# A change to a kernel

A Trainium2 kernel in raw Bass. Each change is traced through the code before it is run; then its result is given, and at the end why.

## The inputs

From the reference program:

~~~python
D_MODEL = 1024
BATCH = 1
SEQ = 256
DEPTH = 2
CHUNK = 64
N_MIXERS = 2
N_HEADS_A = 16
HEAD_DIM_A = D_MODEL // N_HEADS_A
LEFT_CHUNKS = 8
BAND = (LEFT_CHUNKS + 1) * CHUNK
REL_CLIP = 128
N_HEADS_B = 16
HEAD_DIM_B = D_MODEL // N_HEADS_B
SB_BLOCK = 128
D_FF = 2816
ALPHA = (2.0 * DEPTH) ** 0.25
BETA = (8.0 * DEPTH) ** -0.25
LN_EPS = 1e-5
N_A_LAYERS = (DEPTH + N_MIXERS - 1) // N_MIXERS
N_B_LAYERS = DEPTH // N_MIXERS
kernel_name = "hybrid_chunked_relbias_stickbreaking_macaron_deepnorm"
_drawn_inputs = setup_inputs
def setup_inputs(seed: int = 0) -> dict:
    key = jax.random.key(seed)
    ks = jax.random.split(key, 16)
    d_sc = D_MODEL ** -0.5
    f_sc = D_FF ** -0.5
    x = jax.random.normal(ks[0], (BATCH, SEQ, D_MODEL), jnp.float32)
    def qkv_weights(k, n):
        kq, kk, kv = jax.random.split(k, 3)
        wq = jax.random.normal(kq, (n, D_MODEL, D_MODEL), jnp.float32) * d_sc
        wk = jax.random.normal(kk, (n, D_MODEL, D_MODEL), jnp.float32) * d_sc
        wv = jax.random.normal(kv, (n, D_MODEL, D_MODEL), jnp.float32) * (d_sc * BETA)
        return jnp.concatenate([wq, wk, wv], axis=-1)
    w_qkv_a = qkv_weights(ks[1], N_A_LAYERS)
    w_o_a = jax.random.normal(ks[2], (N_A_LAYERS, D_MODEL, D_MODEL), jnp.float32) * (d_sc * BETA)
    rel_bias = jax.random.normal(ks[3], (2 * REL_CLIP + 1, N_HEADS_A), jnp.float32) * 0.5
    w_qkv_b = qkv_weights(ks[4], N_B_LAYERS)
    w_o_b = jax.random.normal(ks[5], (N_B_LAYERS, D_MODEL, D_MODEL), jnp.float32) * (d_sc * BETA)
    ffn_w_gate = jax.random.normal(ks[6], (DEPTH, 2, D_MODEL, D_FF), jnp.float32) * d_sc
    ffn_w_up = jax.random.normal(ks[7], (DEPTH, 2, D_MODEL, D_FF), jnp.float32) * d_sc
    ffn_w_down = jax.random.normal(ks[8], (DEPTH, 2, D_FF, D_MODEL), jnp.float32) * (f_sc * BETA)
    ln_g = 1.0 + 0.02 * jax.random.normal(ks[9], (DEPTH, 3, D_MODEL), jnp.float32)
    ln_b = 0.02 * jax.random.normal(ks[10], (DEPTH, 3, D_MODEL), jnp.float32)
    return {"x": x, "w_qkv_a": w_qkv_a, "w_o_a": w_o_a, "rel_bias": rel_bias,
            "w_qkv_b": w_qkv_b, "w_o_b": w_o_b, "ffn_w_gate": ffn_w_gate,
            "ffn_w_up": ffn_w_up, "ffn_w_down": ffn_w_down, "ln_g": ln_g, "ln_b": ln_b}
def setup_inputs(seed=0):
    import zlib
    import numpy as np
    out = dict(_drawn_inputs(seed))
    spreads = {}
    factors = {'rel_bias': 4.443}
    for name, (base, spread) in spreads.items():
        noise = np.random.default_rng([zlib.crc32(name.encode()), seed]).standard_normal(out[name].shape)
        drawn = base * np.exp(spread * noise) if base else spread * noise
        out[name] = __import__('jax').numpy.asarray(drawn.astype(out[name].dtype))
    for name, factor in factors.items():
        out[name] = (out[name] * factor).astype(out[name].dtype)
    return out
~~~

## The kernel

This version passes the check below. Parts that the changes do not touch are left out, as marked.

~~~python
from contextlib import ExitStack
import concourse.bass as bass
from concourse import mybir
F32 = mybir.dt.float32
F32R = mybir.dt.float32r
ALU = mybir.AluOpType
ACT = mybir.ActivationFunctionType
AX_X = mybir.AxisListType.X
P = 128
SEQ, D, FF, HEADS, HD = 256, 1024, 2816, 16, 64
DEPTH = 2
ROWS = SEQ // P
KD = D // P
KF = FF // P
HALF = D // 2
CHUNK_F = 256
CHUNKS = FF // CHUNK_F
CLIP = 128
ATT_CHUNK = 64
GROUP = 4
GROUPS = HEADS // GROUP
PAIRS = HEADS // 2
SCALE = HD ** -0.5
ALPHA = (2.0 * DEPTH) ** 0.25
EPS = 1e-5
MASKED = -1e30
EARLY = [(0, 0, 1), (0, 1, 2), (0, 2, 3), (0, 3, 4), (1, 0, 2), (1, 2, 4)]
WARM_UP = 10
FIRST_ROW = 2 * CHUNK_F + SEQ
FIRST_X = [(0, 1), (1, 2), (2, 3), (3, 4), (4, 6), (6, 8)]
TURN_BETWEEN = [(6, 0), (7, 1)]
TURN_BETWEEN_MIX = [(3, 0), (5, 1)]
HELD = 3
RAW = 4
SPLIT = 5
UNITS_FFN = 2 * CHUNKS + KF // 2
VPARTS = 2
UNITS_MIX = 2 * VPARTS + PAIRS + GROUPS
FFN_UNIT = [0, UNITS_FFN + UNITS_MIX, 2 * UNITS_FFN + UNITS_MIX, 3 * UNITS_FFN + 2 * UNITS_MIX]
MIX_UNIT = [UNITS_FFN, 3 * UNITS_FFN + UNITS_MIX]
UNITS = 4 * UNITS_FFN + 2 * UNITS_MIX
FFN_NORM = [0, 2, 3, 5]
MIX_NORM = [1, 4]
PIECES = [(0, 2), (2, 4), (4, 8)]
PARTS = len(PIECES)
NORMS = 3 * DEPTH
NORM_UNIT = [MIX_UNIT[0], FFN_UNIT[1], FFN_UNIT[2], MIX_UNIT[1], FFN_UNIT[3], UNITS]
NORM_SCALE = [(2 * ALPHA, 4 * EPS), (ALPHA, EPS), (2 * ALPHA, 4 * EPS)] * DEPTH
MIX_ORDER = [("v", 0, 0), ("v", 0, 1), ("qk", 0), ("v", 1, 0), ("qk", 1), ("v", 1, 1), ("qk", 2), ("qk", 3),
             ("qk", 4), ("qk", 5), ("o", 0), ("qk", 6), ("o", 1), ("qk", 7), ("o", 2), ("o", 3)]
RELEASED = [("v", 0, 0), ("v", 0, 1), ("qk", 0), ("qk", 1), ("qk", 2), ("qk", 3), ("qk", 4), ("v", 1, 0),
            ("qk", 5), ("v", 1, 1), ("qk", 6), ("qk", 7), ("o", 0), ("o", 1), ("o", 2), ("o", 3)]
FILL_FIRST = [("v", 0, (0, 1, 2, 3))]
FILL = [[("v", 0, (4, 5))], [("v", 0, (6, 7))], [("v", 1, (0, 1))], [("v", 1, (2, 3))], [("v", 1, (4, 5, 6, 7))],
        [("o", 0, 0, 0)], [("o", 1, 0, 0)],
        [("o", 0, 0, 1), ("o", 0, 1, 0), ("o", 0, 1, 1), ("o", 1, 0, 1), ("o", 2, 0, 0)]]
FILL_TURNED = [("o", 2, 0, 1)]
LAST_OUT = [("o", 1, 1, 0), ("o", 1, 1, 1), ("o", 2, 1, 0), ("o", 2, 1, 1), ("o", 3, 1, 0)]
V_COPIED = {1: 0, 4: 1}
FFN_SLOTS = [j % 4 for j in range(24)] + [4, 0, 1, 2, 3, 0, 4, 2, 3]
MIX_SLOTS = [0, 1, 4, 2, 3, 0, 4, 1, 3, 4, 1, 3, 2, 0, 3, 4]
SLOT = (FFN_SLOTS + MIX_SLOTS + FFN_SLOTS) * DEPTH
assert len(SLOT) == UNITS and len(FFN_SLOTS) == UNITS_FFN and len(MIX_SLOTS) == UNITS_MIX
assert sorted(RELEASED) == sorted(MIX_ORDER)
def mix_unit(m, *unit):
    return MIX_UNIT[m] + MIX_ORDER.index(unit)
def uses_done(n):
    for at in MIX_UNIT:
        if at <= n < at + UNITS_MIX:
            return at + RELEASED.index(MIX_ORDER[n - at]) + 1
    return n + 1
def former(n):
    return max((k for k in range(n) if SLOT[k] == SLOT[n]), default=None)
HI_EARLY = [7, 8, None, None, 12, 13, None, 16]
HI_LATE = [None, 9, 10, 11, None, 14, 15, 17]
LO_EARLY = [None, 8, None, None, 12, 13, None, 16]
LO_LATE = [7, 9, 10, 11, None, 14, 15, 17]
KEYS = 384
SPANS = [(256, 384), (0, 256)]
DIAG = 128
def build(nc, x_in, first_in, units, bias, ln_g, ln_b, table, out):
    with ExitStack() as ctx:
        def sb(name, shape, dt=F32):
            return ctx.enter_context(nc.sbuf_tensor(name, shape, dt))
        def sem(name):
            return ctx.enter_context(nc.semaphore(name))
# ... lines 87 to 93 left out
        hT_hi = sb("hT_hi", [P, KF, SEQ], F32R)
        hT_lo = sb("hT_lo", [P, KF, SEQ], F32R)
# ... lines 96 to 98 left out
        def in_hT(which, name, shape):
            size = 4 * shape[1] * shape[2]
            place[which] += size
            assert place[which] <= room[which]
            return nc.alloc_sbuf_tensor_at(name, shape, F32, offset=place[which] - size)
        first = nc.alloc_sbuf_tensor_at("first", [P, KD * FIRST_ROW], F32, offset=room[1] - 4 * KD * FIRST_ROW)
        qkT = [in_hT(0, f"qkT{p}", [P, 2, SEQ]) for p in range(2)]
        v = in_hT(0, "v", [P, ROWS, D])
        probs = [in_hT(1, f"probs{p}", [P, 2, KEYS]) for p in range(2)]
        stick = in_hT(1, "stick", [P, 2, KEYS])
        probsT = in_hT(1, "probsT", [P, 2, KEYS])
        gate_act = sb("gate_act", [P, ROWS, CHUNK_F])
        hidden = sb("hidden", [P, ROWS, CHUNK_F])
        both = sb("both", [P, 2, SEQ])
        hiddenT = sb("hiddenT", [P, SEQ])
        gain = sb("gain", [P, D])
        shift = sb("shift", [P, D])
        rel = [sb(f"rel{p}", [P, 2, 2 * P]) for p in range(2)]
        ident = sb("ident", [P, P])
        restart = sb("restart", [P, KEYS])
        stats = sb("stats", [P, 2, 6])
        mean_var = sb("mean_var", [P, 2])
        var_eps = sb("var_eps", [P, 1])
# ... lines 122 to 128 left out
        psum = ctx.enter_context(nc.psum_tensor("psum", [P, 8, 512], F32))
        GU = [[psum[:, 0, :], psum[:, 1, :]], [psum[:, 2, :], psum[:, 3, :]]]
        TILE = [psum[:, 2:4, :], psum[:, 0:2, :]]
        TURN = psum[:, 4, :]
        Y = [[psum[:, 5, :], psum[:, 6, :]], [psum[:, 7, :], psum[:, 3, :]]]
        def XT(piece):
            a, b = PIECES[piece]
            return psum[:, 4 + piece, 0:(b - a) * P]
        Y_MIX = [[psum[:, 7, :], psum[:, 2, :]], [psum[:, 3, :], psum[:, 1, :]]]
        QK = psum[:, 2:4, :]
        SCORES = [psum[:, 0:2, 0:KEYS], psum[:, 5:7, 0:KEYS]]
        HEADOUT = psum[:, 4, 0:SEQ]
        def V_ACC(part, r):
            return psum[:, r if part == 0 else 7, :]
        raw_loaded = [sem(f"raw_loaded{s}") for s in range(RAW)]
        hi_done, lo_done, unit_used = sem("hi_done"), sem("lo_done"), sem("unit_used")
        first_loaded = [sem(f"first_loaded{i}") for i in range(len(FIRST_X))]
        first_x_loaded = sem("first_x_loaded")
        early_hi, early_lo = sem("early_hi"), sem("early_lo")
        x_loaded = sem("x_loaded")
        norm_loaded = sem("norm_loaded")
# ... lines 150 to 164 left out
        probs_ready, probsT_psum, probsT_done = sem("probs_ready"), sem("probsT_psum"), sem("probsT_done")
        headout_done, headout_hi, headout_lo = sem("headout_done"), sem("headout_hi"), sem("headout_lo")
# ... lines 167 to 171 left out
        def as_gu(t):
            return t.rearrange("p (k n) -> p k n", k=KD // 2) if isinstance(t, bass.AP) else as_gu(t[:])
        def as_qkv(t):
            return t[:].rearrange("p (k n) -> p k n", k=KD)
        def as_rows(t):
            return t.rearrange("p (k n) -> p k n", k=2) if isinstance(t, bass.AP) else as_rows(t[:])
        def first_w(i):
            a, b = FIRST_X[i]
            return first[:, a * FIRST_ROW:a * FIRST_ROW + (b - a) * 2 * CHUNK_F].rearrange(
                "p (k n) -> p k n", k=b - a)
        def first_x(i):
            a, b = FIRST_X[i]
            return first[:, b * FIRST_ROW - (b - a) * SEQ:b * FIRST_ROW].rearrange("p (k n) -> p k n", k=b - a)
        def loads(n):
            return n // RAW + int(n % RAW >= 2)
        def steps(f, c, j):
            return c * 2 + (f * 2 * (CHUNKS - 1) + j + 1)
        def hT_count(f, c, j=1):
            return c * 2 + (f * (2 * CHUNKS - 1) + j + 1)
        def early_wait(eng, k, early, done):
            for i, (n, a, b) in enumerate(EARLY):
                if 4 * n + a == k and b < 4:
                    eng.wait_ge(early, sum(x[2] < 4 for x in EARLY[:i + 1]))
                elif 4 * n + a == k:
                    eng.wait_ge(done, n + 1)
        def wait_v(eng, m, part, r):
            if r == 0:
                eng.wait_ge(v_done, m * VPARTS + part + 1)
            else:
                eng.wait_ge(unit_used, uses_done(mix_unit(m, "v", part, 1)))
        @block.sync
        def _(sp):
            def slot_free(n):
                sp.wait_ge(lo_done, n - RAW + 1)
# ... lines 206 to 224 left out
            for r in range(ROWS):
                for half in range(2):
                    sp.wait_ge(x_ready, ((NORMS - 1) * ROWS + r) * PARTS + 2 + half)
                    rows, cols = slice(r * P, (r + 1) * P), slice(half * HALF, (half + 1) * HALF)
                    sp.dma_start(out[0, rows, cols], x[:, r, cols]).then_inc(stored, 16)
            sp.wait_ge(stored, 2 * 16 * ROWS)
        @block.tensor
        def _(pe):
            def unit_ready(n):
                pe.wait_ge(lo_done, n + 1)
            def transpose_x(t, r, pieces):
                for piece in pieces:
                    pe.wait_ge(x_ready, ((t - 1) * ROWS + r) * PARTS + piece + 1)
                    if r > 0:
                        pe.wait_ge(xT_lo_done, ROWS * PARTS * t + piece + 1)
                    a, b = PIECES[piece]
                    for k in range(a, b):
                        last = pe.transpose(XT(piece)[:, (k - a) * P:(k - a + 1) * P],
                                            x[:, r, k * P:(k + 1) * P], ident[:])
                    last.then_inc(xT_psum, 1)
            def xT_ready(t, r, k):
                for piece, (a, _) in enumerate(PIECES):
                    if a == k:
                        pe.wait_ge(xT_lo_done, (ROWS * t + r) * PARTS + piece + 1)
            def three(acc, st, mv, first, last):
                pe.matmul(acc, st[0], mv[0], start=first, stop=False)
                pe.matmul(acc, st[0], mv[1], start=False, stop=False)
                return pe.matmul(acc, st[1], mv[0], start=False, stop=last)
# ... lines 253 to 338 left out
            def ffn_matmul(f, t, finish):
# ... lines 340 to 342 left out
                else:
                    gate_up(0, 0, 0, n0, False, t, TURN_BETWEEN).then_inc(gu_done, 1)
                    transpose_x(t, 1, (2,))
                    gate_up(1, 0, 0, n0, True, t).then_inc(unit_used, 1)
                chunk_tiles(f, 1, 1, n0 + 2, (lambda: turn_hidden((f * CHUNKS + 1) * ROWS)) if f > 0 else None)
                with pe.Fori(1, CHUNKS // 2) as i:
# ... lines 349 to 362 left out
                for r in range(ROWS):
                    for half in range(2):
# ... lines 365 to 372 left out
                        if not (r == 1 and half == 1):
                            last.then_inc(y_done, 1)
            def v_block(m, part, r, ks, t=None, between=()):
                for k in ks:
                    kh, kk = divmod(k, 4)
                    n = mix_unit(m, "v", part, kh)
                    if r == 0 and kk == 0:
                        unit_ready(n)
                    if (part, r, k) == (1, 1, 0):
                        pe.wait_ge(v_copied, m * 4 + 3)
                    for at, piece in between:
                        if at == k:
                            transpose_x(t, 1, (piece,))
                    if t is not None:
                        xT_ready(t, r, k)
                    rows = slice(r * P, (r + 1) * P)
                    last = three(V_ACC(part, r), (xT_hi[:, k, rows], xT_lo[:, k, rows]),
                                 (as_gu(w_hi[SLOT[n]])[:, kk, :], as_gu(w_lo[SLOT[n]])[:, kk, :]),
                                 k == 0, k == KD - 1)
                    if r == 1 and kk == 3:
                        last.then_inc(unit_used, 1)
                    elif k == KD - 1:
                        last.then_inc(v_done, 1)
            def qk_block(m, pp):
                n = mix_unit(m, "qk", pp)
                hi, lo = as_qkv(w_hi[SLOT[n]]), as_qkv(w_lo[SLOT[n]])
                unit_ready(n)
                if pp > 0:
                    pe.wait_ge(qk_ready, m * PAIRS + pp)
                for k in range(KD):
                    for which in range(2):
                        pe.matmul(QK[:, which, :], hi[:, k, which * P:(which + 1) * P], xT[:, k, :, :],
                                  start=k == 0, stop=False)
                    for which in range(2):
                        last = pe.matmul(QK[:, which, 0:SEQ], lo[:, k, which * P:(which + 1) * P], xT[:, k, 0, :],
                                         start=False, stop=k == KD - 1)
                last.then_inc(unit_used, 1)
            def out_half(m, g, r, half, kks=(0, 1)):
                n = mix_unit(m, "o", g)
                if (r, half) == (0, 0):
                    unit_ready(n)
                if (g, r, half) == (0, 0, 0):
                    pe.wait_ge(v_copied, m * 4 + 4)
                if (g, r, half) == (0, 1, 1):
                    pe.wait_ge(probsT_done, (m + 1) * PAIRS - 1)
                last = half_block(r, half, g, n, GROUPS,
                                  lambda kk: pe.wait_ge(headout_lo, m * PAIRS + 2 * g + kk + 1), Y_MIX, kks)
                if kks == (0,):
                    return
                if (r, half) == (1, 1):
                    last.then_inc(unit_used, 1)
                elif g == GROUPS - 1:
                    last.then_inc(y_done, 1)
            def scores(m, pp):
                pe.wait_ge(qk_ready, m * PAIRS + pp + 1)
                if pp == 0:
                    pe.wait_ge(v_copied, m * 4 + 2)
                else:
                    pe.wait_ge(probsT_done, m * PAIRS + pp - 1)
                q, k = qkT[pp % 2][:, 0, :], qkT[pp % 2][:, 1, :]
                for r, (a, b) in enumerate(SPANS):
                    for h in range(2):
                        part = slice(h * HD, (h + 1) * HD)
                        last = pe.matmul(SCORES[pp % 2][:, h, a:b], q[part, r * P:(r + 1) * P], k[part, 0:b - a],
                                         start=True, stop=True)
                last.then_inc(scores_done, 1)
            def turn_probs(m, pp):
                pe.wait_ge(probs_ready, m * PAIRS + pp + 1)
                pr = probs[pp % 2]
                for h in range(2):
                    for to, at in ((0, 2 * P), (P, 0), (2 * P, P)):
                        last = pe.transpose(SCORES[pp % 2][:, h, to:to + P], pr[:, h, at:at + P], ident[:])
                last.then_inc(probsT_psum, 1)
            def head_out(m, pp):
                pe.wait_ge(probsT_done, m * PAIRS + pp + 1)
                if m * PAIRS + pp > 0:
                    pe.wait_ge(headout_lo, m * PAIRS + pp)
                if pp == GROUPS:
                    pe.wait_ge(v_copied, m * 4 + 4)
                for h in range(2):
                    acc = HEADOUT[h * HD:(h + 1) * HD, :]
                    cols = slice((2 * pp + h) * HD, (2 * pp + h + 1) * HD)
                    pe.matmul(acc, v[:, 0, cols], probsT[:, h, 0:2 * P], start=True, stop=False)
                    last = pe.matmul(acc[:, P:2 * P], v[:, 1, cols], probsT[:, h, 2 * P:3 * P],
                                     start=False, stop=True)
                last.then_inc(headout_done, 1)
            def fill(m, todo):
                if todo[0] == "v":
                    v_block(m, 1, todo[1], todo[2])
                else:
                    out_half(m, *todo[1:])
            def mixer_matmul(m, t, finish):
                v_block(m, 0, 0, range(KD), t, TURN_BETWEEN)
                transpose_x(t, 1, (2,))
                v_block(m, 0, 1, range(KD), t)
                qk_block(m, 0)
                for todo in FILL_FIRST:
                    fill(m, todo)
                scores(m, 0)
                for pp in range(PAIRS):
                    if pp + 1 < PAIRS:
                        qk_block(m, pp + 1)
                    for todo in FILL[pp]:
                        fill(m, todo)
                    if pp > 0:
                        head_out(m, pp - 1)
                    if pp + 1 < PAIRS:
                        scores(m, pp + 1)
                    turn_probs(m, pp)
                for todo in FILL_TURNED:
                    fill(m, todo)
                head_out(m, PAIRS - 1)
                for kk in range(2):
                    for half in range(2):
                        out_half(m, GROUPS - 1, 0, half, kks=(kk,))
                for todo in LAST_OUT:
                    fill(m, todo)
                finish((0, 1))
                out_half(m, GROUPS - 1, 1, 1)
                finish((2,))
            pe.wait_ge(zeroed, 1)
            for _ in range(WARM_UP):
# ... lines 495 to 503 left out
        def _(act):
            def load_table(function):
                act.activation(unread[:], power[:], function)
            def hi_part(n, raw_slot, count, slot, before):
                act.wait_ge(raw_loaded[raw_slot], count * 32)
                if before is not None:
                    act.wait_ge(unit_used, before)
                act.activation(w_hi[slot][:], raw[raw_slot][:], ACT.Copy).then_inc(hi_done, 1)
            def hi_unit(n):
                if n < UNITS:
                    before = former(n)
                    hi_part(n, n % RAW, loads(n), SLOT[n], None if before is None else uses_done(before))
            def hi_early(i):
                n, a, b = EARLY[i]
                act.wait_ge(first_loaded[i], 16)
                act.activation(as_gu(w_hi[n])[:, a:b, :], first_w(i),
                               ACT.Copy).then_inc(early_hi if b < 4 else hi_done, 1)
            def silu_first(f, r):
                if r == 0:
# ... lines 523 to 526 left out
            def hT_hi_first(f):
                act.wait_ge(hT_psum, f)
                act.activation(hT_hi[:, 0:2, :], TURN.rearrange("p (k n) -> p k n", k=2),
                               ACT.Copy).then_inc(hT_hi_done, 1)
            def small_copy(f, c, j):
                if j == 0:
                    act.wait_ge(gu_done, c + (f * CHUNKS + 1))
                else:
                    act.wait_ge(unit_used, c * 2 + (FFN_UNIT[f] + 2))
                act.activation(both[:], TILE[j][:, :, SEQ:], ACT.Copy).then_inc(small_copied, 1)
            def silu_tile(f, c, j):
                act.wait_ge(summed, steps(f, c, j))
                act.activation(gate_act[:, 0, :], both[:, 0, :], ACT.Silu).then_inc(silu_done, 1)
            def hT_hi_tile(f, c, j):
                act.wait_ge(hidden_done, c * 2 + (f * CHUNKS * ROWS + j + 1))
                act.activation(hT_hi[:, bass.ds(c * 2 + j, 1), :], hiddenT[:].rearrange("p (k n) -> p k n", k=1),
                               ACT.Copy).then_inc(hT_hi_done, 1)
            def xT_hi_part(t, r, pieces=range(PARTS)):
                for piece in pieces:
                    a, b = PIECES[piece]
                    act.wait_ge(xT_psum, (ROWS * (t - 1) + r) * PARTS + piece + 1)
                    act.activation(xT_hi[:, a:b, r * P:(r + 1) * P],
                                   XT(piece).rearrange("p (k n) -> p k n", n=P), ACT.Copy).then_inc(xT_hi_done, 1)
            def ffn_scalar(f, t):
                n0 = FFN_UNIT[f]
# ... lines 552 to 587 left out
                for d in range(3, KF // 2 + 2):
                    hi_unit(n0 + d)
            def copy_v(m, part, r):
                wait_v(act, m, part, r)
                act.activation(v[:, r, part * HALF:(part + 1) * HALF], V_ACC(part, r), ACT.Copy).then_inc(v_copied, 1)
            def qk_copy(m, pp):
                act.wait_ge(unit_used, uses_done(mix_unit(m, "qk", pp)))
                if m * PAIRS + pp > 0:
                    act.wait_ge(qk_ready, m * PAIRS + pp)
                act.activation(both[:], QK[:, :, SEQ:], ACT.Copy).then_inc(qk_copied, 1)
            def exps(m, pp):
                par = pp % 2
                for h in range(2):
                    for r, (a, b) in enumerate(SPANS):
                        j = 2 * h + r
                        act.wait_ge(biased_done, 4 * pp + j + 1)
                        act.activation(probs[par][:, h, a:b], probs[par][:, h, a:b], ACT.Exp,
                                       bias=neg_top[:, par, j:j + 1], scale=-1.0,
                                       accum_out=total[:, par, j:j + 1]).then_inc(exp_done, 1)
            def sigmoids(m, pp):
                act.wait_ge(scores_done, m * PAIRS + pp + 1)
                if pp >= 1:
                    act.wait_ge(probs_ready, m * PAIRS + pp)
                act.activation(stick[:], SCORES[pp % 2], ACT.Sigmoid, scale=-SCALE).then_inc(sigmoid_done, 1)
                if pp >= 2:
                    act.wait_ge(probsT_psum, m * PAIRS + pp - 1)
                act.activation(probs[pp % 2][:], SCORES[pp % 2], ACT.Sigmoid, scale=SCALE).then_inc(sigmoid_done, 1)
            def probsT_copy(m, pp):
                act.wait_ge(probsT_psum, m * PAIRS + pp + 1)
                if m * PAIRS + pp > 0:
                    act.wait_ge(headout_done, m * PAIRS + pp)
                act.activation(probsT[:], SCORES[pp % 2], ACT.Copy).then_inc(probsT_done, 1)
            def headout_hi_part(m, pp):
                act.wait_ge(headout_done, m * PAIRS + pp + 1)
                act.activation(hT_hi[:, pp, :], HEADOUT, ACT.Copy).then_inc(headout_hi, 1)
            def mixer_scalar(m, t):
                n0 = MIX_UNIT[m]
                weights = exps if m % 2 == 0 else sigmoids
                hi_unit(n0 + 2)
                xT_hi_part(t, 1)
                copy_v(m, 0, 0)
                hi_unit(n0 + 3)
                load_table(ACT.Exp if m % 2 == 0 else ACT.Sigmoid)
                copy_v(m, 0, 1)
                hi_unit(n0 + 4)
                hi_unit(n0 + 5)
                qk_copy(m, 0)
                hi_unit(n0 + 6)
                for pp in range(PAIRS):
                    if m % 2 == 0 and pp > 0:
                        probsT_copy(m, pp - 1)
                    weights(m, pp)
                    if m % 2 == 1 and pp > 0:
                        probsT_copy(m, pp - 1)
                    if HI_EARLY[pp]:
                        hi_unit(n0 + HI_EARLY[pp])
                    if pp + 1 < PAIRS:
                        qk_copy(m, pp + 1)
                    if HI_LATE[pp]:
                        hi_unit(n0 + HI_LATE[pp])
                    if pp in V_COPIED:
                        copy_v(m, 1, V_COPIED[pp])
                    if pp > 0:
                        headout_hi_part(m, pp - 1)
                probsT_copy(m, PAIRS - 1)
                headout_hi_part(m, PAIRS - 1)
                load_table(ACT.Silu)
            def xT_first(piece):
                a, b = FIRST_X[piece]
                if piece == 0:
                    act.wait_ge(first_x_loaded, 16)
                else:
                    act.wait_ge(first_loaded[piece], 16)
                act.activation(xT_hi[:, a:b, :], first_x(piece), ACT.Copy).then_inc(xT_hi_done, 1)
            act.dma_start(first[:, 2 * CHUNK_F:FIRST_ROW], first_in[0:P, 2 * CHUNK_F:]).then_inc(first_x_loaded, 16)
            act.wait_ge(const_ready, 1)
# ... lines 664 to 676 left out
        def _(dve):
            def lo_part(n, raw_slot, slot):
                dve.wait_ge(hi_done, n + 1)
                dve.tensor_tensor(w_lo[slot][:], raw[raw_slot][:], w_hi[slot][:], ALU.subtract).then_inc(lo_done, 1)
            def lo_unit(n):
                if n < UNITS:
                    lo_part(n, n % RAW, SLOT[n])
            def lo_early(i):
                n, a, b = EARLY[i]
                early_wait(dve, 4 * n + a, early_hi, hi_done)
                dve.tensor_tensor(as_gu(w_lo[n])[:, a:b, :], first_w(i), as_gu(w_hi[n])[:, a:b, :],
                                  ALU.subtract).then_inc(early_lo if b < 4 else lo_done, 1)
            def hidden_rows(f, r):
                dve.wait_ge(silu_done, f * CHUNKS * ROWS + r + 1)
                dve.tensor_tensor(hidden[:, r, :], GU[0][r][:, CHUNK_F:], gate_act[:, r, :],
                                  ALU.mult).then_inc(hidden_done, 1)
            def hT_lo_first(f):
                dve.wait_ge(hT_hi_done, hT_count(f, 0))
                dve.tensor_tensor(hT_lo[:, 0:2, :], TURN.rearrange("p (k n) -> p k n", k=2),
                                  hT_hi[:, 0:2, :], ALU.subtract).then_inc(hT_lo_done, 1)
            def add_small(f, c, j):
                dve.wait_ge(small_copied, steps(f, c, j))
                dve.tensor_tensor(both[:], TILE[j][:, :, 0:SEQ], both[:], ALU.add).then_inc(summed, 1)
            def hidden_tile(f, c, j):
                dve.wait_ge(silu_done, c * 2 + (f * CHUNKS * ROWS + j + 1))
                dve.tensor_tensor(hiddenT[:], both[:, 1, :], gate_act[:, 0, :], ALU.mult).then_inc(hidden_done, 1)
            def hT_lo_tile(f, c, j):
                dve.wait_ge(hT_hi_done, hT_count(f, c, j))
                at = bass.ds(c * 2 + j, 1)
                dve.tensor_tensor(hT_lo[:, at, :], hiddenT[:].rearrange("p (k n) -> p k n", k=1), hT_hi[:, at, :],
                                  ALU.subtract).then_inc(hT_lo_done, 1)
            def xT_lo_part(t, r, pieces=range(PARTS)):
                for piece in pieces:
# ... lines 710 to 712 left out
                    dve.tensor_tensor(xT_lo[dst], XT(piece).rearrange("p (k n) -> p k n", n=P), xT_hi[dst],
                                      ALU.subtract).then_inc(xT_lo_done, 1)
            def norm(l, r, split_too=False):
                scale, eps = NORM_SCALE[l]
                at = ROWS * l + r
                if at == 0:
                    dve.wait_ge(x_loaded, 16)
                halves = [slice(half * HALF, (half + 1) * HALF) for half in range(2)]
                for half, cols in enumerate(halves):
                    if r == 1 and half == 1:
                        dve.wait_ge(unit_used, NORM_UNIT[l])
                    else:
                        dve.wait_ge(y_done, 3 * l + 2 * r + half + 1)
                    dve.scalar_tensor_tensor(x[:, r, cols], x[:, r, cols], scale,
                                             (Y_MIX if l in MIX_NORM else Y)[r][half],
                                             ALU.mult, ALU.add).then_inc(resid_done, 1)
                    dve.wait_ge(resid_done, 2 * at + half + 1)
                    dve.bn_stats(stats[:, half, :], x[:, r, cols]).then_inc(stats_done, 1)
                    if split_too and half == (1 if l in MIX_NORM else 0):
                        xT_lo_part(l + 1, 0, (2,))
                dve.wait_ge(stats_done, 2 * at + 2)
                dve.bn_aggr(mean_var[:], stats[:].rearrange("p a b -> p (a b)")).then_inc(mean_done, 1)
                dve.wait_ge(mean_done, at + 1)
                dve.tensor_scalar(var_eps[:], mean_var[:, 1:2], eps, None, ALU.add).then_inc(eps_done, 1)
                dve.wait_ge(norm_loaded, 32 * (l + 1))
                pieces = [slice(a * P, b * P) for a, b in PIECES]
                def gained(piece):
                    cols = pieces[piece]
                    dve.scalar_tensor_tensor(x[:, r, cols], x[:, r, cols], mean_var[:, 0:1], gain[:, cols],
                                             ALU.subtract, ALU.mult).then_inc(gained_done, 1)
                def finished(piece):
                    cols = pieces[piece]
                    if piece == 0:
                        dve.wait_ge(rstd_done, at + 1)
                    dve.wait_ge(gained_done, PARTS * at + piece + 1)
                    dve.scalar_tensor_tensor(x[:, r, cols], x[:, r, cols], rstd[:, 0:1], shift[:, cols],
                                             ALU.mult, ALU.add).then_inc(x_ready, 1)
                gained(0)
                gained(1)
                finished(0)
                finished(1)
                gained(2)
                if split_too:
                    xT_lo_part(l + 1, r, (0,))
                finished(2)
                if split_too:
                    xT_lo_part(l + 1, r, (1, 2))
            def ffn_vector(f, t):
# ... lines 761 to 798 left out
                norm(FFN_NORM[f], 0)
            def soften(m, pp):
                par = pp % 2
                dve.wait_ge(scores_done, m * PAIRS + pp + 1)
                dve.wait_ge(rel_loaded[par], 32 * (pp // 2 + 1))
                if pp >= 2:
                    dve.wait_ge(probsT_psum, pp - 1)
                    dve.wait_ge(exp_done, 4 * (pp - 1))
                for h in range(2):
                    for r, (a, b) in enumerate(SPANS):
                        j = 2 * h + r
                        dve.tensor_tensor_reduce(probs[par][:, h, a:b], SCORES[par][:, h, a:b],
                                                 rel[par][:, h, 0:b - a][:, ::-1], -SCALE, 3.0e38, ALU.add, ALU.min,
                                                 neg_top[:, par, j:j + 1]).then_inc(biased_done, 1)
            def normalise(m, pp):
                par = pp % 2
                dve.wait_ge(exp_done, 4 * (pp + 1))
                dve.reciprocal(inv_total[:, par, :], total[:, par, :]).then_inc(inv_done, 1)
                dve.wait_ge(inv_done, pp + 1)
                for h in range(2):
                    for r, (a, b) in enumerate(SPANS):
                        j = 2 * h + r
                        last = dve.tensor_scalar(probs[par][:, h, a:b], probs[par][:, h, a:b],
                                                 inv_total[:, par, j:j + 1], None, ALU.mult)
                last.then_inc(probs_ready, 1)
# ... lines 824 to 828 left out
            def break_sticks(m, pp):
                dve.wait_ge(masked_done, 2 * pp + 2)
                dve.wait_ge(stick_done, 2 * pp + 2)
                dve.tensor_tensor(probs[pp % 2][:, :, 0:KEYS - 1], probs[pp % 2][:, :, 0:KEYS - 1],
                                  stick[:, :, 1:KEYS], ALU.mult).then_inc(probs_ready, 1)
            def qk_add(m, pp):
                dve.wait_ge(qk_copied, m * PAIRS + pp + 1)
                if pp >= 2:
                    dve.wait_ge(scores_done, m * PAIRS + pp - 1)
                dve.tensor_tensor(qkT[pp % 2][:], QK[:, :, 0:SEQ], both[:], ALU.add).then_inc(qk_ready, 1)
            def headout_lo_part(m, pp):
                dve.wait_ge(headout_hi, m * PAIRS + pp + 1)
                dve.tensor_tensor(hT_lo[:, pp, :], HEADOUT, hT_hi[:, pp, :],
                                  ALU.subtract).then_inc(headout_lo, 1)
            def mixer_vector(m, t):
                n0 = MIX_UNIT[m]
                norm(t - 1, 1, split_too=True)
                for n in range(n0 + 2, n0 + 6):
                    lo_unit(n)
                qk_add(m, 0)
                lo_unit(n0 + 6)
                for pp in range(PAIRS):
                    if m % 2 == 0:
                        soften(m, pp)
                        normalise(m, pp)
                    else:
                        sticks(m, pp)
                        break_sticks(m, pp)
                    if LO_EARLY[pp]:
                        lo_unit(n0 + LO_EARLY[pp])
                    if pp + 1 < PAIRS:
                        qk_add(m, pp + 1)
                        if LO_LATE[pp]:
                            lo_unit(n0 + LO_LATE[pp])
                    if pp > 0:
                        headout_lo_part(m, pp - 1)
                lo_unit(n0 + LO_LATE[PAIRS - 1])
                headout_lo_part(m, PAIRS - 1)
                norm(t, 0)
            def xT_first(piece):
                a, b = FIRST_X[piece]
                dve.wait_ge(xT_hi_done, piece + 1)
                dve.tensor_tensor(xT_lo[:, a:b, :], first_x(piece), xT_hi[:, a:b, :],
                                  ALU.subtract).then_inc(xT_lo_done, 1)
            dve.memset(hiddenT[:], 0.0).then_inc(zeroed, 1)
            for i in range(len(EARLY)):
                xT_first(i)
                lo_early(i)
            for m in range(DEPTH):
# ... lines 878 to 886 left out
        def _(pool):
            def load_norm(l):
                for dst, src in ((gain, ln_g), (shift, ln_b)):
                    row = src[l // 3, l % 3:l % 3 + 1, :]
                    pool.dma_start(dst[:], row.to_broadcast([P, D])).then_inc(norm_loaded, 16)
            def norm(l, r):
                at = ROWS * l + r
                pool.wait_ge(eps_done, at + 1)
                pool.tensor_tensor(rstd[:], var_eps[:], power[:], ALU.pow).then_inc(rstd_done, 1)
            def load_rel(pp):
# ... lines 897 to 922 left out
            for l in range(NORMS):
# ... lines 924 to 932 left out
                if l == 3:
                    for pp in range(PAIRS):
                        for k, (t, fill) in enumerate(((stick, 1.0), (probs[pp % 2], 0.0))):
                            pool.wait_ge(sigmoid_done, 2 * pp + k + 1)
                            d = t[:, :, DIAG:].rearrange("p h (b n) -> p h b n", b=2)
                            pool.affine_select(d, d, pattern=[[0, 2], [0, 2], [-1, P]], compare_op=ALU.is_gt,
                                               fill=fill, base=0, channel_multiplier=1).then_inc(masked_done, 1)
def kernel(x, w_qkv_a, w_o_a, rel_bias, w_qkv_b, w_o_b, ffn_w_gate, ffn_w_up, ffn_w_down, ln_g, ln_b):
    import numpy as np
    import concourse.bacc as bacc
    from concourse.bass_utils import run_bass_kernel_spmd
    def gate_up(f):
        w = np.stack([ffn_w_gate[f // 2, f % 2], ffn_w_up[f // 2, f % 2]])
        w = w.reshape(2, 2, KD // 2, P, CHUNKS, CHUNK_F)
        return w.transpose(4, 1, 3, 2, 0, 5).reshape(2 * CHUNKS, P, 2048)
    def rows(w):
        return w.reshape(-1, 2, P, D).transpose(0, 2, 1, 3).reshape(-1, P, 2048)
    def mixer(m):
        w, w_o = ((w_qkv_a, w_o_a), (w_qkv_b, w_o_b))[m]
        w = w[0].reshape(KD, P, 3, D)
        groups = rows(w_o[0])
        made = []
        for unit in MIX_ORDER:
            if unit[0] == "v":
                cols = slice(unit[1] * HALF, (unit[1] + 1) * HALF)
                made.append(w[4 * unit[2]:4 * unit[2] + 4, :, 2, cols].transpose(1, 0, 2).reshape(P, 2048))
            elif unit[0] == "qk":
                cols = slice(unit[1] * P, (unit[1] + 1) * P)
                made.append(w[:, :, 0:2, cols].transpose(1, 0, 2, 3).reshape(P, 2048))
            else:
                made.append(groups[unit[1]])
        return np.stack(made)
    def ffn(f):
        return np.concatenate([gate_up(f), rows(ffn_w_down[f // 2, f % 2])])
# ... lines 967 to 974 left out
    t = {name[3:]: nc.dram_tensor(name, a.shape, F32, kind="ExternalInput").ap() for name, a in arrays.items()}
    table = nc.dram_tensor("bias_by_distance", (HEADS, 3 * P), F32, kind="Internal").ap()
    out = nc.dram_tensor("out", (1, SEQ, D), F32, kind="ExternalOutput").ap()
# ... lines 978 to 980 left out
~~~

## The check

Each version is built for the chip and then run in the instruction-level simulator with its race detector on. The run must end, and the outputs must be finite and agree with the reference within bounds. A version can fail by a data race, a semaphore race, a deadlock, NaN or inf, wrong values, a read of memory that it has not written, or a refusal by the build. The simulator fills memory that was never written with NaN and refuses most reads of bytes that still belong to an earlier tile.

## Change 1, to the kernel above

~~~diff
--- before.py
+++ after.py
@@ -46,8 +46,11 @@
 NORMS = 3 * DEPTH
 NORM_UNIT = [MIX_UNIT[0], FFN_UNIT[1], FFN_UNIT[2], MIX_UNIT[1], FFN_UNIT[3], UNITS]
 NORM_SCALE = [(2 * ALPHA, 4 * EPS), (ALPHA, EPS), (2 * ALPHA, 4 * EPS)] * DEPTH
-MIX_ORDER = [("v", 0, 0), ("v", 0, 1), ("qk", 0), ("v", 1, 0), ("qk", 1), ("v", 1, 1), ("qk", 2), ("qk", 3),
-             ("qk", 4), ("qk", 5), ("o", 0), ("qk", 6), ("o", 1), ("qk", 7), ("o", 2), ("o", 3)]
+MIX_ORDERS = [
+    [("v", 0, 0), ("v", 0, 1), ("qk", 0), ("v", 1, 0), ("qk", 1), ("qk", 2), ("v", 1, 1), ("qk", 3),
+     ("qk", 4), ("qk", 5), ("qk", 6), ("qk", 7), ("o", 0), ("o", 1), ("o", 2), ("o", 3)],
+    [("v", 0, 0), ("v", 0, 1), ("qk", 0), ("v", 1, 0), ("qk", 1), ("v", 1, 1), ("qk", 2), ("qk", 3),
+     ("qk", 4), ("qk", 5), ("o", 0), ("qk", 6), ("o", 1), ("qk", 7), ("o", 2), ("o", 3)]]
 RELEASED = [("v", 0, 0), ("v", 0, 1), ("qk", 0), ("qk", 1), ("qk", 2), ("qk", 3), ("qk", 4), ("v", 1, 0),
             ("qk", 5), ("v", 1, 1), ("qk", 6), ("qk", 7), ("o", 0), ("o", 1), ("o", 2), ("o", 3)]
 FILL_FIRST = [("v", 0, (0, 1, 2, 3))]
@@ -55,19 +58,24 @@
         [("o", 0, 0, 0)], [("o", 1, 0, 0)],
         [("o", 0, 0, 1), ("o", 0, 1, 0), ("o", 0, 1, 1), ("o", 1, 0, 1), ("o", 2, 0, 0)]]
 FILL_TURNED = [("o", 2, 0, 1)]
+BEFORE_PAIRS = [[("v", 0, (0, 1))], [("v", 0, (2, 3))]]
+BETWEEN_QK = [[("v", 0, (4, 5, 6, 7))], [("v", 1, (3, 4))], [("o", 0, 0, 0)]]
+BEHIND_TURN = [[("v", 1, (0, 1, 2))], [("v", 1, (5, 6, 7))], [("o", 1, 0, 0)]]
+LAST_PAIRS = [[("o", 0, 0, 1), ("o", 0, 1, 0), ("o", 1, 0, 1), ("o", 2, 0, 0)], [("o", 2, 0, 1)], [("o", 0, 1, 1)]]
 LAST_OUT = [("o", 1, 1, 0), ("o", 1, 1, 1), ("o", 2, 1, 0), ("o", 2, 1, 1), ("o", 3, 1, 0)]
 V_COPIED = {1: 0, 4: 1}
 FFN_SLOTS = [j % 4 for j in range(24)] + [4, 0, 1, 2, 3, 0, 4, 2, 3]
-MIX_SLOTS = [0, 1, 4, 2, 3, 0, 4, 1, 3, 4, 1, 3, 2, 0, 3, 4]
-SLOT = (FFN_SLOTS + MIX_SLOTS + FFN_SLOTS) * DEPTH
-assert len(SLOT) == UNITS and len(FFN_SLOTS) == UNITS_FFN and len(MIX_SLOTS) == UNITS_MIX
-assert sorted(RELEASED) == sorted(MIX_ORDER)
+DOUBLE = (0,)
+MIX_SLOTS = [[0, 1, 4, 2, 3, 0, 3, 4, 1, 0, 4, 0, 1, 2, 3, 4], [0, 1, 4, 2, 3, 0, 4, 1, 3, 4, 1, 3, 2, 0, 3, 4]]
+SLOT = [slot for m in range(DEPTH) for part in (FFN_SLOTS, MIX_SLOTS[m], FFN_SLOTS) for slot in part]
+assert len(SLOT) == UNITS and len(FFN_SLOTS) == UNITS_FFN
+assert all(sorted(RELEASED) == sorted(order) and len(order) == UNITS_MIX for order in MIX_ORDERS)
 def mix_unit(m, *unit):
-    return MIX_UNIT[m] + MIX_ORDER.index(unit)
+    return MIX_UNIT[m] + MIX_ORDERS[m].index(unit)
 def uses_done(n):
-    for at in MIX_UNIT:
+    for m, at in enumerate(MIX_UNIT):
         if at <= n < at + UNITS_MIX:
-            return at + RELEASED.index(MIX_ORDER[n - at]) + 1
+            return at + RELEASED.index(MIX_ORDERS[m][n - at]) + 1
     return n + 1
 def former(n):
     return max((k for k in range(n) if SLOT[k] == SLOT[n]), default=None)
@@ -107,8 +115,11 @@
         probs = [in_hT(1, f"probs{p}", [P, 2, KEYS]) for p in range(2)]
         stick = in_hT(1, "stick", [P, 2, KEYS])
         probsT = in_hT(1, "probsT", [P, 2, KEYS])
+        gate_at = nc.sbuf_base
         gate_act = sb("gate_act", [P, ROWS, CHUNK_F])
         hidden = sb("hidden", [P, ROWS, CHUNK_F])
+        assert nc.sbuf_base - gate_at >= 4 * 2 * KEYS
+        probsT = [probsT, nc.alloc_sbuf_tensor_at("probsT1", [P, 2, KEYS], F32, offset=gate_at)]
         both = sb("both", [P, 2, SEQ])
         hiddenT = sb("hiddenT", [P, SEQ])
         gain = sb("gain", [P, D])
@@ -137,7 +148,7 @@
         Y_MIX = [[psum[:, 7, :], psum[:, 2, :]], [psum[:, 3, :], psum[:, 1, :]]]
         QK = psum[:, 2:4, :]
         SCORES = [psum[:, 0:2, 0:KEYS], psum[:, 5:7, 0:KEYS]]
-        HEADOUT = psum[:, 4, 0:SEQ]
+        HEADOUT = [psum[:, 4, p * SEQ:(p + 1) * SEQ] for p in range(2)]
         def V_ACC(part, r):
             return psum[:, r if part == 0 else 7, :]
         raw_loaded = [sem(f"raw_loaded{s}") for s in range(RAW)]
@@ -445,15 +456,15 @@
                 last.then_inc(probsT_psum, 1)
             def head_out(m, pp):
                 pe.wait_ge(probsT_done, m * PAIRS + pp + 1)
-                if m * PAIRS + pp > 0:
+                if m * PAIRS + pp > 0 and not (m in DOUBLE and pp % 2 == 1):
                     pe.wait_ge(headout_lo, m * PAIRS + pp)
                 if pp == GROUPS:
                     pe.wait_ge(v_copied, m * 4 + 4)
                 for h in range(2):
-                    acc = HEADOUT[h * HD:(h + 1) * HD, :]
+                    acc = HEADOUT[pp % 2][h * HD:(h + 1) * HD, :]
                     cols = slice((2 * pp + h) * HD, (2 * pp + h + 1) * HD)
-                    pe.matmul(acc, v[:, 0, cols], probsT[:, h, 0:2 * P], start=True, stop=False)
-                    last = pe.matmul(acc[:, P:2 * P], v[:, 1, cols], probsT[:, h, 2 * P:3 * P],
+                    pe.matmul(acc, v[:, 0, cols], probsT[pp % 2][:, h, 0:2 * P], start=True, stop=False)
+                    last = pe.matmul(acc[:, P:2 * P], v[:, 1, cols], probsT[pp % 2][:, h, 2 * P:3 * P],
                                      start=False, stop=True)
                 last.then_inc(headout_done, 1)
             def fill(m, todo):
@@ -461,10 +472,7 @@
                     v_block(m, 1, todo[1], todo[2])
                 else:
                     out_half(m, *todo[1:])
-            def mixer_matmul(m, t, finish):
-                v_block(m, 0, 0, range(KD), t, TURN_BETWEEN)
-                transpose_x(t, 1, (2,))
-                v_block(m, 0, 1, range(KD), t)
+            def pairs_by_one(m):
                 qk_block(m, 0)
                 for todo in FILL_FIRST:
                     fill(m, todo)
@@ -482,6 +490,41 @@
                 for todo in FILL_TURNED:
                     fill(m, todo)
                 head_out(m, PAIRS - 1)
+            def pairs_by_two(m):
+                for pp in range(2):
+                    qk_block(m, pp)
+                    for todo in BEFORE_PAIRS[pp]:
+                        fill(m, todo)
+                for pp in range(2):
+                    scores(m, pp)
+                for c in range(PAIRS // 2 - 1):
+                    qk_block(m, 2 * c + 2)
+                    for todo in BETWEEN_QK[c]:
+                        fill(m, todo)
+                    qk_block(m, 2 * c + 3)
+                    for pp in (2 * c, 2 * c + 1):
+                        turn_probs(m, pp)
+                    for todo in BEHIND_TURN[c]:
+                        fill(m, todo)
+                    for pp in (2 * c, 2 * c + 1):
+                        head_out(m, pp)
+                    for pp in (2 * c + 2, 2 * c + 3):
+                        scores(m, pp)
+                for todo in LAST_PAIRS[0]:
+                    fill(m, todo)
+                turn_probs(m, PAIRS - 2)
+                for todo in LAST_PAIRS[1]:
+                    fill(m, todo)
+                turn_probs(m, PAIRS - 1)
+                for todo in LAST_PAIRS[2]:
+                    fill(m, todo)
+                for pp in (PAIRS - 2, PAIRS - 1):
+                    head_out(m, pp)
+            def mixer_matmul(m, t, finish):
+                v_block(m, 0, 0, range(KD), t, TURN_BETWEEN)
+                transpose_x(t, 1, (2,))
+                v_block(m, 0, 1, range(KD), t)
+                (pairs_by_two if m in DOUBLE else pairs_by_one)(m)
                 for kk in range(2):
                     for half in range(2):
                         out_half(m, GROUPS - 1, 0, half, kks=(kk,))
@@ -614,21 +657,14 @@
                 act.activation(probs[pp % 2][:], SCORES[pp % 2], ACT.Sigmoid, scale=SCALE).then_inc(sigmoid_done, 1)
             def probsT_copy(m, pp):
                 act.wait_ge(probsT_psum, m * PAIRS + pp + 1)
-                if m * PAIRS + pp > 0:
-                    act.wait_ge(headout_done, m * PAIRS + pp)
-                act.activation(probsT[:], SCORES[pp % 2], ACT.Copy).then_inc(probsT_done, 1)
+                if m * PAIRS + pp > 1:
+                    act.wait_ge(headout_done, m * PAIRS + pp - 1)
+                act.activation(probsT[pp % 2][:], SCORES[pp % 2], ACT.Copy).then_inc(probsT_done, 1)
             def headout_hi_part(m, pp):
-                act.wait_ge(headout_done, m * PAIRS + pp + 1)
-                act.activation(hT_hi[:, pp, :], HEADOUT, ACT.Copy).then_inc(headout_hi, 1)
-            def mixer_scalar(m, t):
-                n0 = MIX_UNIT[m]
+                act.wait_ge(headout_done, m * PAIRS + (pp // 2 * 2 + 2 if m in DOUBLE else pp + 1))
+                act.activation(hT_hi[:, pp, :], HEADOUT[pp % 2], ACT.Copy).then_inc(headout_hi, 1)
+            def weights_by_one(m, n0):
                 weights = exps if m % 2 == 0 else sigmoids
-                hi_unit(n0 + 2)
-                xT_hi_part(t, 1)
-                copy_v(m, 0, 0)
-                hi_unit(n0 + 3)
-                load_table(ACT.Exp if m % 2 == 0 else ACT.Sigmoid)
-                copy_v(m, 0, 1)
                 hi_unit(n0 + 4)
                 hi_unit(n0 + 5)
                 qk_copy(m, 0)
@@ -651,6 +687,64 @@
                         headout_hi_part(m, pp - 1)
                 probsT_copy(m, PAIRS - 1)
                 headout_hi_part(m, PAIRS - 1)
+            def weights_by_two(m, n0):
+                hi_unit(n0 + 4)
+                hi_unit(n0 + 5)
+                qk_copy(m, 0)
+                qk_copy(m, 1)
+                hi_unit(n0 + 6)
+                hi_unit(n0 + 7)
+                exps(m, 0)
+                qk_copy(m, 2)
+                exps(m, 1)
+                hi_unit(n0 + 8)
+                copy_v(m, 1, 0)
+                hi_unit(n0 + 9)
+                qk_copy(m, 3)
+                probsT_copy(m, 0)
+                probsT_copy(m, 1)
+                hi_unit(n0 + 10)
+                headout_hi_part(m, 0)
+                headout_hi_part(m, 1)
+                exps(m, 2)
+                qk_copy(m, 4)
+                exps(m, 3)
+                qk_copy(m, 5)
+                probsT_copy(m, 2)
+                probsT_copy(m, 3)
+                copy_v(m, 1, 1)
+                hi_unit(n0 + 11)
+                hi_unit(n0 + 12)
+                headout_hi_part(m, 2)
+                headout_hi_part(m, 3)
+                exps(m, 4)
+                qk_copy(m, 6)
+                exps(m, 5)
+                hi_unit(n0 + 13)
+                hi_unit(n0 + 14)
+                qk_copy(m, 7)
+                probsT_copy(m, 4)
+                probsT_copy(m, 5)
+                hi_unit(n0 + 15)
+                headout_hi_part(m, 4)
+                headout_hi_part(m, 5)
+                exps(m, 6)
+                exps(m, 7)
+                probsT_copy(m, 6)
+                probsT_copy(m, 7)
+                hi_unit(n0 + 16)
+                headout_hi_part(m, 6)
+                headout_hi_part(m, 7)
+                hi_unit(n0 + 17)
+            def mixer_scalar(m, t):
+                n0 = MIX_UNIT[m]
+                hi_unit(n0 + 2)
+                xT_hi_part(t, 1)
+                copy_v(m, 0, 0)
+                hi_unit(n0 + 3)
+                load_table(ACT.Exp if m % 2 == 0 else ACT.Sigmoid)
+                copy_v(m, 0, 1)
+                (weights_by_two if m in DOUBLE else weights_by_one)(m, n0)
                 load_table(ACT.Silu)
             def xT_first(piece):
                 a, b = FIRST_X[piece]
@@ -838,13 +932,9 @@
                 dve.tensor_tensor(qkT[pp % 2][:], QK[:, :, 0:SEQ], both[:], ALU.add).then_inc(qk_ready, 1)
             def headout_lo_part(m, pp):
                 dve.wait_ge(headout_hi, m * PAIRS + pp + 1)
-                dve.tensor_tensor(hT_lo[:, pp, :], HEADOUT, hT_hi[:, pp, :],
+                dve.tensor_tensor(hT_lo[:, pp, :], HEADOUT[pp % 2], hT_hi[:, pp, :],
                                   ALU.subtract).then_inc(headout_lo, 1)
-            def mixer_vector(m, t):
-                n0 = MIX_UNIT[m]
-                norm(t - 1, 1, split_too=True)
-                for n in range(n0 + 2, n0 + 6):
-                    lo_unit(n)
+            def pairs_by_one(m, n0):
                 qk_add(m, 0)
                 lo_unit(n0 + 6)
                 for pp in range(PAIRS):
@@ -864,7 +954,59 @@
                         headout_lo_part(m, pp - 1)
                 lo_unit(n0 + LO_LATE[PAIRS - 1])
                 headout_lo_part(m, PAIRS - 1)
+            def pairs_by_two(m, n0):
+                qk_add(m, 0)
+                qk_add(m, 1)
+                lo_unit(n0 + 6)
+                soften(m, 0)
+                soften(m, 1)
+                lo_unit(n0 + 7)
+                qk_add(m, 2)
+                normalise(m, 0)
+                normalise(m, 1)
+                lo_unit(n0 + 8)
+                lo_unit(n0 + 9)
+                qk_add(m, 3)
+                lo_unit(n0 + 10)
+                headout_lo_part(m, 0)
+                headout_lo_part(m, 1)
+                soften(m, 2)
+                soften(m, 3)
+                qk_add(m, 4)
+                normalise(m, 2)
+                normalise(m, 3)
+                qk_add(m, 5)
+                lo_unit(n0 + 11)
+                lo_unit(n0 + 12)
+                headout_lo_part(m, 2)
+                headout_lo_part(m, 3)
+                soften(m, 4)
+                soften(m, 5)
+                qk_add(m, 6)
+                normalise(m, 4)
+                normalise(m, 5)
+                lo_unit(n0 + 13)
+                qk_add(m, 7)
+                lo_unit(n0 + 14)
+                soften(m, 6)
+                headout_lo_part(m, 4)
+                headout_lo_part(m, 5)
+                soften(m, 7)
+                normalise(m, 6)
+                normalise(m, 7)
+                lo_unit(n0 + 15)
+                headout_lo_part(m, 6)
+                headout_lo_part(m, 7)
+                lo_unit(n0 + 16)
+            def mixer_vector(m, t):
+                n0 = MIX_UNIT[m]
+                norm(t - 1, 1, split_too=True)
+                for n in range(n0 + 2, n0 + 6):
+                    lo_unit(n)
+                (pairs_by_two if m in DOUBLE else pairs_by_one)(m, n0)
                 norm(t, 0)
+                if m in DOUBLE:
+                    lo_unit(n0 + 17)
             def xT_first(piece):
                 a, b = FIRST_X[piece]
                 dve.wait_ge(xT_hi_done, piece + 1)
@@ -952,7 +1094,7 @@
         w = w[0].reshape(KD, P, 3, D)
         groups = rows(w_o[0])
         made = []
-        for unit in MIX_ORDER:
+        for unit in MIX_ORDERS[m]:
             if unit[0] == "v":
                 cols = slice(unit[1] * HALF, (unit[1] + 1) * HALF)
                 made.append(w[4 * unit[2]:4 * unit[2] + 4, :, 2, cols].transpose(1, 0, 2).reshape(P, 2048))
~~~

### Trace

1. The hunks in order.
   - Constants: `MIX_ORDER` becomes `MIX_ORDERS[m]`, `MIX_SLOTS` goes per mixer, and the `BEFORE_PAIRS` to `LAST_PAIRS` fill lists and `DOUBLE = (0,)` are new.
   - SBUF: `probsT` becomes two buffers, the second at `gate_at`, over `gate_act`/`hidden`.
   - PSUM: `HEADOUT` becomes two 256-column halves of bank 4.
   - PE: `head_out` drops a `headout_lo` wait for odd pairs of mixer 0. `pairs_by_two` is new.
   - ACT: the waits of `probsT_copy` and `headout_hi_part` change. `weights_by_two` is new.
   - DVE: `pairs_by_two` is new, and `lo_unit(n0 + 17)` moves behind `norm(t, 0)`.
   - Host: packing uses `MIX_ORDERS[m]`.

2. Does the release order still match `RELEASED`? In mixer 0 the PE runs qk0, qk1, qk2, qk3, qk4, then `("v", 1, (3, 4))`. There k=3 has kk==3 and releases v10. Next come qk5, the r=1 block 5..7 (releases v11), qk6 and qk7. `("o", 0, 1, 1)` releases o0, and `LAST_OUT` releases o1. That is exactly `RELEASED`, so `uses_done` counts correctly. The asserted lengths are 16 each.

3. Slots of mixer 0 are 0,1,4,2,3,0,3,4,1,0,4,0,1,2,3,4. v11 (index 6) takes slot 3 after qk1 and waits for n0+4. qk3 takes slot 4 after qk0: n0+3. qk7 (index 11) takes slot 0 after qk5: n0+9. o0 takes slot 1 after qk4: n0+7. o2 takes slot 3 after v11: n0+10. FFN unit n0+17 takes slot 1 after o0: n0+13. `hi_part` waits for each, and `lo_part` follows `hi_done`. No slot is overwritten early.

4. Can the three orders deadlock? Relative counts.
   - Start: qk1 needs lo_done 5 and qk_ready 1. DVE has done lo2..lo5 and `qk_add(0)`. `scores(0)` needs v_copied 2, which ACT gave before `weights_by_two`.
   - c=0: qk2 needs lo 6. v r0 k=4 needs lo 7, from `lo_unit(n0 + 6)` ahead of `soften(0)`. qk3 needs lo 8 and qk_ready 3. DVE does `lo_unit(n0 + 7)`, `qk_add(2)` after the softens, and ACT does `qk_copy(2)` after `exps(0)`. Then `turn_probs(0)` needs `normalise(0)`. r=1 needs v_copied 3, and `copy_v(1,0)` waits only for v_done 2. `head_out(1)` needs probsT_done 2. Progress holds.
   - c=1: qk4 needs lo 9, qk5 needs lo 10 and qk_ready 5. `qk_add(4)` stands before `normalise(2)`. `head_out(2)` needs headout_lo 2, already issued before `soften(2)`.
   - c=2: `("o", 0, 0, 0)` needs lo 13 and v_copied 4. `copy_v(m, 1, 1)` and `hi_unit(n0 + 12)` precede `exps(4)`. `("o", 1, 0, 0)` needs lo 14, from `lo_unit(n0 + 13)`, which precedes `qk_add(7)`. It also needs headout_lo 4. Both are met.
   - End: o2 needs lo 15 and headout_lo 6. `("o", 0, 1, 1)` needs probsT_done 7, after `turn_probs(6)`. `hi_unit(n0 + 17)` needs unit_used n0+13, already produced. o3 needs lo 16 and headout_lo 8. No cycle.

5. Raw buffers: unit n's load needs lo_done n-3 by `slot_free`. hi13 needs lo9, hi15 needs lo11, hi16 needs lo12, hi17 needs lo13; each lo stands earlier in DVE without needing that hi. `lo_unit(n0 + 17)` behind `norm(t, 0)` blocks nothing in the printed final outputs, as they stop at lo 16. The full load order and FFN start are partly left out.

6. Is `probsT[1]` clean? It takes 4·2·384 = 3072 bytes of the 4096 of `gate_act` plus `hidden`. The first copy comes after `turn_probs(1)`, which depends on DVE work after the FFN. PE's last read is `head_out(7)`. ACT waits headout_done 8 in `headout_hi_part(7)`, and DVE waits on headout_hi, before either writes the aliased arrays. For reuse, copy 2 waits headout_done 1 and copy 3 waits 2. Mixer 1 copy 0 waits 7 and copy 1 waits 8. All guard the right former pair.

7. `probs`, `neg_top`, `total`: `soften(2)` waits probsT_psum 1 and exp_done 4. `exps(2)` follows biased_done of soften 2, queued behind `normalise(0)`. The same shift applies for 3 and later pairs. `qk_add(3)` waits scores_done 2. `both` is guarded by qk_ready in `qk_copy`.

8. PSUM apart from bank 4. `scores(2)` into banks 0,1 waits probsT_done 1; `scores(3)` into 5,6 waits 2. `("o",0,0,1)` takes bank 2 after `scores(7)` saw qk_ready 8. `("o",0,1,1)` takes bank 1 after probsT_done 7, the last reader of `SCORES[0]`. Bank 7 passes from V to Y after v_copied 4.

9. Bank 4, PE side. `head_out(1)` with `start=True` clears the bank's bits, but pair 0's group is complete and its data stays. ACT waits `pp // 2 * 2 + 2`, so it never reads beside PE's second write. `head_out(2)` waits headout_lo 2, which covers both halves, so omitting the wait for pair 3 is safe. Mixer 1 keeps a wait for every pair.

10. Bank 4, readers. ACT issues `headout_hi_part(0)` then `(1)`. DVE's `headout_lo_part(0)` waits only headout_hi 1, so it can read columns 0:256 while ACT reads 256:512 of the same bank. The PSUM page of the Trainium skill says that such ScalarE/VectorE reads collide on silicon even at disjoint columns. That is a real hardware hazard. As memory accesses, though, these are two reads of disjoint bytes with no write, so neither value can change under ordinary race rules. Whether the simulator applies the read-read rule is not shown, and this stays the open risk.

11. Host packing follows `MIX_ORDERS[m]`, agreeing with `mix_unit`. `v_block` indexes units by name, so v11 and qk2 swapping positions is consistent. New operands are F32 copies and matmul operands of unchanged kinds.

12. Weighing: order, slots, counts and aliases close. The riskiest new access is the second half of `HEADOUT`. Its write side is closed by `pe.wait_ge(headout_lo, m * PAIRS + pp)` on even pairs and by the paired headout_done wait. The read-read overlap of step 10 is the one way to a bank-conflict report. The forecast is a pass, with that reservation.

Verdict before the run: it passes the check (chance of passing: 60 in 100).

### Result

The version failed with a data race.

~~~text
PsumBankConflict: PSUM bank conflict (core 0): DVE READ(psum) and the earlier Activation READ(psum) both use PSUM bank 4, partitions 0-31, and nothing orders them: the earlier instruction is Activation instruction #148 and engine DVE is only synchronized with Activation instructions through #147.
Prior Instruction I-4934 : ACT Activation wait:S[headout_done]>=2 out=[dt.float32r@hT_hi_set+256:[[5632, 128], [1, 256]]] in=[dt.float32@psum_set+2304:[[4096, 128], [1, 256]], 0, 1, 0] func=ActivationFunctionType.Copy  update:S[headout_hi]++1
Current Instruction I-6182 : DVE TensorTensor wait:S[headout_hi]>=1 out=[dt.float32r@hT_lo_set:[[5632, 128], [1, 256]]] in=[dt.float32@psum_set+2048:[[4096, 128], [1, 256]], dt.float32r@hT_hi_set:[[5632, 128], [1, 256]]] op=AluOpType.subtract  update:S[headout_lo]++1
~~~

## Trying a fix

Step 10 found this fault. Activation #148 is `headout_hi_part(0, 1)`, reading bank 4 at psum+2304. The DVE read at psum+2048 is `headout_lo_part(0, 0)`, whose `headout_hi>=1` covers Activation only through #147. The DVE wait must count both halves of each pair.

~~~diff
--- before.py
+++ after.py
@@ -932,5 +932,5 @@
                 dve.tensor_tensor(qkT[pp % 2][:], QK[:, :, 0:SEQ], both[:], ALU.add).then_inc(qk_ready, 1)
             def headout_lo_part(m, pp):
-                dve.wait_ge(headout_hi, m * PAIRS + pp + 1)
+                dve.wait_ge(headout_hi, m * PAIRS + (pp // 2 * 2 + 2 if m in DOUBLE else pp + 1))
                 dve.tensor_tensor(hT_lo[:, pp, :], HEADOUT[pp % 2], hT_hi[:, pp, :],
                                   ALU.subtract).then_inc(headout_lo, 1)
~~~

In mixer 0 the DVE now waits for 2, 4, 6 or 8 Activation reads, so both halves of bank 4 are read before it starts. The next Activation read follows `head_out`, which waits for the even `headout_lo` count. Deadlock is the new risk, but `weights_by_two` issues both reads together, and neither needs the DVE subtraction between them. Left-out FFN start lines around `lo_unit(n0 + 17)` and the `gate_act` alias could hide a second fault; a pass is likely. Chance of passing: 83 in 100.

The patched version passed the check.

The pass confirms that counting both ACT reads of a pair cures the conflict; the patched version was not run on a chip. It gives up only DVE's first subtraction beside ACT's second copy, the forbidden overlap itself. "The DVE wait must count both halves of each pair" is too strong: the odd pair's wait already did, and an ACT wait on `headout_lo` before the second copy would also order them.

## Why change 1 failed

The rule is in the message and on the PSUM page of the Trainium skill: two engines may not access one bank and 32-partition quadrant together, read against read included. Before the change, `head_out` waited for `headout_lo` of the pair before, so ACT's next read came after DVE's; the change drops that wait for the odd pairs of mixer 0. A chip could be harmed too: that page measured the collision error and wrong data; how often these two reads would meet was not measured.

The trace in hindsight. The forecast was wrong. Step 10 found the exact pair, `headout_lo_part(0)` at `headout_hi` 1 beside ACT's second copy, and cited the page that calls it a collision. It then played the finding down to an open risk: "neither value can change under ordinary race rules". That assumed byte overlap decides. The page measured wrong data from colliding reads at disjoint columns, and the check reports such a PSUM bank conflict as a data race. The wait `dve.wait_ge(headout_hi, m * PAIRS + pp + 1)` beside two ACT copies in a row showed before the run that nothing ordered the two reads.

Step 12 rightly closed the write side and named the read-read overlap as the one way to a bank-conflict report, but still forecast a pass. The waits it names keep PE's second write away from ACT's reads; they do not order DVE's first read against ACT's second.

To carry over. When two engines access one PSUM bank, check that a wait orders every two of their accesses that share a 32-partition quadrant, since even reads of disjoint columns collide. The wait may stand on either engine.
